# Gated delta-rule attention and causal pooling block with normalised output projection

A Trainium2 kernel in Tile, and a series of changes to it. Each change is traced through the code, then its result is given.

The kernel works through 2048 tokens in two blocks of 1024, each projected in halves of 512 columns with float32r high and low parts accumulated in PSUM. For each of four heads, `delta` builds a decayed matrix `At` for eight 128-token chunks. It inverts the 32 diagonal 32×32 blocks by forward substitution in `Ai` and `X`, assembles `Tt` through two block levels, and runs the chunk recurrence on `S`. Pooling groups share the same projection stream, and a tail multiplies the stored rows by `w_out`, adds the residual and normalises. Every step is an event with a slot number; `trace_events` traces them in slot order, ties in insertion order, and PE keeps that order. Tile supplies the semaphores and gives out the slots of each tag.

## The inputs

The reference program's inputs, by name, type and shape:

~~~text
x: float32 [1, 2048, 1024]
norm_w: float32 [1, 1024]
w_in: float32 [1, 1024, 3080]
pool_w: float32 [1, 4, 128, 128]
pool_scale: float32 [1, 512]
conv_w: float32 [1, 4, 1536]
a_log: float32 [1, 4]
dt_bias: float32 [1, 4]
dn_norm_w: float32 [1, 128]
w_out: float32 [1, 1024, 1024]
final_norm_w: float32 [1024]
~~~

## The kernel

This version passes the check below. Parts that the changes do not touch are left out, as marked.

~~~python
from contextlib import ExitStack
import concourse.bass as bass
import concourse.tile as tile
from concourse import mybir
from concourse._compat import with_exitstack
F32 = mybir.dt.float32
F32R = mybir.dt.float32r
I32 = mybir.dt.int32
AF = mybir.ActivationFunctionType
ALU = mybir.AluOpType
AX = mybir.AxisListType
P = 128
SEQ = 2048
D = 1024
KT = D // P
TB = 1024
NB = SEQ // TB
HALF = 512
NHALF = TB // HALF
NC = TB // P
NCH = HALF // P
HEADS = 4
GROUPS = 4
WINDOWS = (2, 4, 8, 16)
HALO = 16
CONV = 4
EPS = 1e-6
G = 4
BS = 32
NBLK = P // BS
COLS = BS // G
MAGIC = float(0x5F3759DF)
L_LEV, L_CH = (3.3, 2.3, 2.3, 2.3, 2.3, 2.7), (1.2, 1.2, 1.6)
L_CH0 = 3.2
L_CONV, L_SCAT, L_GAT, L_INV, L_FIN, L_POOL, L_GATE = 9, 5.5, 5.0, 28, 15.0, 12, 15
L_RB = (5.5, 4.25, 5.25, 4.25)
L_ROW, L_GROW, L_SUMS, L_DEC = 3.0, 2.5, 2, 4.0
L_KK, L_Q, L_QK, L_SPLIT, L_W = 1.5, 6.5, 1.5, 20, 30
L_ROW0, L_SQ1, L_SQB, L_X, L_GR0, L_GR, L_GCOL = (16.0, 18.0), 13.5, -40, 44, 21.5, 5.5, 2.75
PAIRED = 2
X_TAGS = (
    (("dec", 4), ("dec", 4), ("dec", 4), ("kdec", 2)),
    (("dec", 4), ("kdec", 2), ("kT", 2), ("kT", 2)),
)
WO_TAGS = ("At", "Ai", "Tt", "vT")
T_TAGS = {
    "T1": (("kT", 2), ("kT", 2), ("qT", 2), ("qT", 2)),
    "T2": (("kdec", 2), ("kdec", 2), ("sz", 2), ("sz", 2)),
    "T3": (("At",), ("Ai",), ("Tt",), ("vT",)),
}
E_PU, E_PZ, E_Q, E_K, E_V, E_Z = 0, 4, 8, 12, 16, 20
C_ID, C_CNT, C_TMP = 0, 128, 192
C_LE, C_GT, C_X0 = 192, 320, 448
C_ALL = C_X0 + BS * COLS
def host_constants():
# ... lines 56 to 60 left out
    c[:, C_GT : C_GT + P] = i[:, None] > i[None, :]
    for gi, w in enumerate(WINDOWS):
        t = np.arange(HALO)
        c[:, C_CNT + gi * HALO : C_CNT + (gi + 1) * HALO] = w / np.minimum(t + 1, w)
    x0 = np.zeros((P, COLS, BS), np.float32)
    for p in range(P):
        for ii in range(COLS):
            x0[p, ii, p // (NC * NBLK) + G * ii] = 1.0
    c[:, C_X0:] = x0.reshape(P, -1)
    return c
@with_exitstack
def hymba_kernel(
    ctx: ExitStack,
    tc: tile.TileContext,
    x: bass.AP,
    xT: bass.AP,
# ... lines 77 to 89 left out
):
    nc = tc.nc
    PSUM = bass.MemoryType.PSUM
    cp = ctx.enter_context(tc.tile_pool(name="cp", bufs=1))
    sp = ctx.enter_context(tc.tile_pool(name="sp", bufs=1))
    pp = ctx.enter_context(tc.tile_pool(name="pp", bufs=3, space=PSUM))
    pd = ctx.enter_context(tc.tile_pool(name="pd", bufs=2, space=PSUM))
    pc = ctx.enter_context(tc.tile_pool(name="pc", bufs=2, space=PSUM))
    po = ctx.enter_context(tc.tile_pool(name="po", bufs=1, space=PSUM))
    dp = ctx.enter_context(tc.tile_pool(name="dp", bufs=1, space=bass.MemoryType.DRAM))
    def st(shape, dt, tag, bufs=1):
        return sp.tile(shape, dt, tag=tag, name=tag, bufs=bufs)
    def ct(shape, dt, name):
        return cp.tile(shape, dt, tag=name, name=name)
# ... lines 104 to 141 left out
    def prepare_constants(tri):
        nc.scalar.copy(whl[:, :, 0:8], wba)
        nc.vector.tensor_tensor(out=whl[:, :, 8:16], in0=wba, in1=whl[:, :, 0:8], op=ALU.subtract)
        nc.scalar.copy(le_r, tri[:, 0])
        nc.scalar.copy(gt_r, tri[:, 1])
        nc.vector.memset(ones, 1.0)
        nc.scalar.copy(ones_r, ones)
        nc.scalar.activation(nega, nega, AF.Exp)
        nc.vector.tensor_scalar(out=nega, in0=nega, scalar1=-1.0, scalar2=None, op0=ALU.mult)
    y_dram = dp.tile([SEQ // P, P, KT, P], F32, tag="y_dram", name="y_dram")
    def rsqrt(y, v, shape):
        xh = st(shape, F32, "nr_x", 2)
        a = st(shape, F32, "nr_a", 2)
        nc.vector.tensor_scalar(
            out=y.bitcast(I32), in0=v.bitcast(I32), scalar1=-0.5, scalar2=MAGIC, op0=ALU.mult, op1=ALU.add
        )
        nc.vector.tensor_scalar(out=xh, in0=v, scalar1=-0.5, scalar2=None, op0=ALU.mult)
        for _ in range(3):
            nc.vector.tensor_tensor(out=a, in0=y, in1=y, op=ALU.mult)
            nc.vector.tensor_tensor(out=a, in0=a, in1=xh, op=ALU.mult)
            nc.vector.scalar_tensor_tensor(out=y, in0=a, scalar=1.5, in1=y, op0=ALU.add, op1=ALU.mult)
    def split_lo(eng, lo, full, hi):
        eng.tensor_tensor(out=lo, in0=full, in1=hi, op=ALU.subtract)
    def load_x(b, hf, i, env):
        t0 = b * TB + hf * HALF
        if i == 0:
            env["x"] = {}
            env["n"] = (st([P, KT, HALF], F32R, "nh", 2), st([P, KT, HALF], F32R, "nl", 2))
        env["x"][i] = xk = st([P, 2, HALF], F32, *X_TAGS[hf][i])
        step = 1 if b == 0 and hf == 0 and i == 0 else 2
        for j in range(0, 2, step):
            nc.sync.dma_start(xk[:, j : j + step], xT[:, 2 * i + j : 2 * i + j + step, t0 : t0 + HALF])
    def split_x(k, env):
        xk = env["x"][k // 2][:, k % 2]
        nh, nl = env["n"]
        nc.scalar.activation(nh[:, k], xk, AF.Copy, scale=nw[:, k : k + 1])
        nc.vector.scalar_tensor_tensor(
            out=nl[:, k], in0=xk, scalar=nw[:, k : k + 1], in1=nh[:, k], op0=ALU.mult, op1=ALU.subtract
        )
    def square_x(k, env):
        xk = env["x"][k // 2][:, k % 2]
        if k == 0:
            env["ss"] = ss = st([P, HALF], F32, "sacc", 2)
            nc.scalar.activation(ss, xk, AF.Square)
        else:
            ss = env["ss"]
            sq = st([P, HALF], F32, "acc", 3)
            nc.scalar.activation(sq, xk, AF.Square)
            eng = nc.vector if k % 2 else nc.gpsimd
            eng.tensor_tensor(out=ss, in0=ss, in1=sq, op=ALU.add)
    def row_scale(env):
        ps = pd.tile([P, HALF], F32, tag="pd", name="pss")
# ... lines 194 to 206 left out
    def broadcast(env):
        ps = pd.tile([P, HALF], F32, tag="pd", name="psr")
        nc.tensor.matmul(ps, ones, env["dg"].rearrange("p a b -> p (a b)"), start=True, stop=True)
        env["rb"] = rb = st([P, HALF], F32, "rb", 3)
        nc.scalar.copy(rb, ps)
    def gate_rows(n, hf, gt):
        nh, nl = n[hf]["n"]
        gt["psba"] = ps = pp.tile([P, HALF], F32, tag="pp", name="psba")
        for k in range(KT):
            nc.tensor.matmul(ps[0:16], whl[:, k], nh[:, k], start=(k == 0), stop=False)
            nc.tensor.matmul(ps[0:8], whl[:, k, 0:8], nl[:, k], start=False, stop=(k == KT - 1))
    def gate_scale(n, hf, gt):
        gt["ba"] = ba = st([16, HALF], F32, "ba")
        nc.vector.tensor_tensor(out=ba, in0=gt["psba"][0:16], in1=n[hf]["rb"][0:16], op=ALU.mult)
    def gate_turn(hf, gt):
        if hf == 0:
            gt["tok"] = st([P, NC, 16], F32, "batok")
        tp = pd.tile([P, NCH, 16], F32, tag="pd", name="tp")
        for j in range(NCH):
            nc.tensor.transpose(tp[:, j], gt["ba"][:, j * P : (j + 1) * P], ident[0:16, 0:16])
        nc.vector.tensor_copy(gt["tok"][:, hf * NCH : (hf + 1) * NCH], tp)
# ... lines 228 to 269 left out
    def gate_sums(gt):
        sh = [P, HEADS, NC]
        gh, gl = gt["gh"], gt["gl"]
        ps = pd.tile([P, HALF], F32, tag="pd", name="psg")
# ... lines 274 to 284 left out
    def decay(gt, h, hf):
# ... lines 286 to 301 left out
        ps = pd.tile([P, HALF], F32, tag="pd", name="psd")
# ... lines 303 to 318 left out
    def at(slot, fn, *args):
        events.append((slot, len(events), fn, args, False))
    def paced(slot, fn, *args):
        events.append((slot, len(events), fn, args, True))
    def trace_events():
        traced = nc.cur_bb.bb.instructions
        no_sync = mybir.DependencyInfo(mybir.DependencyClass.NoSync, mybir.DependencyReason.DATA)
        last = None
        for _, _, fn, args, held in sorted(events, key=lambda e: e[:2]):
            start = len(traced)
            fn(*args)
            new = traced[start:]
            for ins in new:
                if held and ins.engine != mybir.EngineType.PE:
                    tc.add_manual_dep(ins, last.name, no_sync, reason="paced")
            last = next((ins for ins in reversed(new) if ins.engine == mybir.EngineType.PE), last)
    def load_w(w, et, first):
        w["hi"] = st([P, KT, P], F32R, "wh", 3)
        w["lo"] = st([P, KT, P], F32R, "wl", 3)
        if first:
            w["raw"] = wr = st([P, KT, P], F32, *first)
            step = KT // 2
            for k in range(0, KT, step):
                nc.sync.dma_start(wr[:, k : k + step], w_in[et, :, k : k + step])
        else:
            nc.gpsimd.dma_start(w["hi"], w_in[et])
    def split_w(w, et, first, part):
        if first:
            ks = slice(part * KT // 2, (part + 1) * KT // 2)
            nc.scalar.copy(w["hi"][:, ks], w["raw"][:, ks])
            split_lo(nc.vector, w["lo"][:, ks], w["raw"][:, ks], w["hi"][:, ks])
        else:
            nc.scalar.activation(w["lo"], w["hi"].bitcast(F32), AF.Copy, scale=-1.0)
            nc.gpsimd.dma_start(w["lo"], w_in[et], accum_op=ALU.add)
    def project(u, w, n, hf, k):
        nh, nl = n[hf]["n"]
        if k == 0:
            pool, tag = (pc, "pc") if u.get("spare") else (pp, "pp")
            u["ps"] = pool.tile([P, HALF], F32, tag=tag, name="ps")
        ps = u["ps"]
        nc.tensor.matmul(ps, w["hi"][:, k], nh[:, k], start=(k == 0), stop=False)
        nc.tensor.matmul(ps, w["hi"][:, k], nl[:, k], start=False, stop=False)
        nc.tensor.matmul(ps, w["lo"][:, k], nh[:, k], start=False, stop=(k == KT - 1))
# ... lines 362 to 380 left out
    def gate(u, dst, rb):
        nc.vector.tensor_tensor(out=dst, in0=u["ps"], in1=rb, op=ALU.mult)
        nc.scalar.activation(dst, dst, AF.Silu)
    def store_y(kt, b, hf, yt):
        t0 = b * NC + hf * NCH
        nc.sync.dma_start(
            y_dram[t0 : t0 + NCH, :, kt].rearrange("t p c -> p t c"), yt.rearrange("p (t c) -> p t c", t=NCH)
        )
    def pool_mix(u, b, gi, hf, rb):
        ps = u["ps"]
        ub = st([P, HALO + HALF], F32, "u", 3)
# ... lines 392 to 414 left out
    def pool_out(u, b, gi, hf, res):
        pm = pp.tile([P, HALF], F32, tag="pp", name="pm")
        nc.tensor.matmul(pm, pw[:, gi], u["mix"], start=True, stop=True)
        yt = st([P, HALF], F32, "yt", 2)
        nc.vector.scalar_tensor_tensor(
            out=yt,
            in0=pm,
            scalar=psc[:, gi : gi + 1],
            in1=res["szp"],
            op0=ALU.mult,
            op1=ALU.mult,
        )
        store_y(gi, b, hf, yt)
    def delta(b, h, res, gt, ends, ready):
        S = state[:, h]
        e = {}
        def alloc():
            e["dec"] = gt["dec", h]
            e["kdec"] = st([P, NC, P], F32, "kdec", 2)
            e["At"] = st([P, NC, P], F32, "At", 1)
            for name in ("sqk", "sqq", "vk", "sm", "rki", "so", "f"):
                e[name] = st([P, NC], F32, name, 2)
        def transposes(src, hf):
            tp = pd.tile([P, NCH, P], F32, tag="pd", name="tp")
            for j in range(NCH):
                c = hf * NCH + j
                nc.tensor.transpose(tp[:, j], src[:, c * P : (c + 1) * P], ident)
            return tp
        def sum_squares(tp, dst, hf):
            for j in range(NCH):
                c = hf * NCH + j
                junk = st([P, P], F32, "sqj", 2)
                nc.scalar.activation(junk, tp[:, j], AF.Square, accum_out=dst[:, c : c + 1])
        def prep_k(hf):
            cs = slice(hf * NCH, (hf + 1) * NCH)
            tp = transposes(res["kT"], hf)
            sum_squares(tp, e["sqk"], hf)
            for j in range(NCH):
                c = hf * NCH + j
                nc.scalar.activation(e["kdec"][:, c], tp[:, j], AF.Copy, scale=gt["ex"][:, 1, h, c : c + 1])
            vk, sm = e["vk"], e["sm"]
            nc.vector.tensor_scalar(out=vk[:, cs], in0=e["sqk"][:, cs], scalar1=EPS, scalar2=None, op0=ALU.add)
            nc.vector.reciprocal(out=sm[:, cs], in_=vk[:, cs])
            nc.vector.tensor_tensor(out=sm[:, cs], in0=sm[:, cs], in1=gt["beta"][:, h, cs], op=ALU.mult)
        def prep_kk(hf):
            kT, At = res["kT"], e["At"]
            kk = pd.tile([P, NCH, P], F32, tag="pd", name="kk")
            for j in range(NCH):
                ck = kT[:, (hf * NCH + j) * P : (hf * NCH + j + 1) * P]
                nc.tensor.matmul(kk[:, j], ck, ck, start=True, stop=True)
            for j in range(NCH):
                c = hf * NCH + j
                nc.vector.scalar_tensor_tensor(
                    out=At[:, c],
                    in0=kk[:, j],
                    scalar=e["sm"][:, c : c + 1],
                    in1=e["dec"][:, c],
                    op0=ALU.mult,
                    op1=ALU.mult,
                )
        def scatter():
            At = e["At"]
            e["Ai"] = Ai = st([P, BS, BS], F32, "Ai")
            w = Ai[BS : 2 * BS].rearrange("p i (c s) -> p c i s", s=NBLK)
            for s in range(NBLK):
                o = BS * s
                copy = nc.scalar.copy if s % 2 else nc.vector.tensor_copy
                copy(w[:, :, :, s], At[o : o + BS, :, o : o + BS])
            nc.vector.transpose(Ai[0:BS].rearrange("p j i -> p i j"), Ai[BS : 2 * BS])
            nc.scalar.copy(Ai[2 * BS : 3 * BS], Ai[0:BS])
            nc.vector.tensor_copy(Ai[3 * BS :], Ai[0:BS])
            nc.vector.tensor_copy(Ai[BS : 2 * BS], Ai[0:BS])
            e["X"] = X = st([P, COLS, BS], F32, "X")
            nc.sync.dma_start(X, x0)
        def norms():
            nc.vector.tensor_copy(e["rki"], e["vk"])
            rsqrt(e["rki"], e["vk"], [P, NC])
            nc.vector.tensor_tensor(out=e["rki"], in0=e["rki"], in1=e["vk"], op=ALU.mult)
        def prep_q(hf):
            sum_squares(transposes(res["qT"], hf), e["sqq"], hf)
        def prep_qk(hf):
            kT, qT, dec = res["kT"], res["qT"], e["dec"]
            cs = slice(hf * NCH, (hf + 1) * NCH)
            qp = pd.tile([P, NCH, P], F32, tag="pd", name="qp")
            for j in range(NCH):
                t = slice((hf * NCH + j) * P, (hf * NCH + j + 1) * P)
                nc.tensor.matmul(qp[:, j], kT[:, t], qT[:, t], start=True, stop=True)
            nc.vector.tensor_tensor(out=dec[:, cs], in0=qp, in1=dec[:, cs], op=ALU.mult)
        def prep_v(hf):
            if hf == 0:
                e["v0"] = st([P, NC, P], F32, "v0")
            vp = transposes(res["vT"], hf)
            for j in range(NCH):
                c = hf * NCH + j
                nc.scalar.activation(e["v0"][:, c], vp[:, j], AF.Copy, scale=e["rki"][:, c : c + 1])
        def inverse(j):
            X, Ai = e["X"], e["Ai"]
            n = j // G + 1
            w = BS - 1 - j
            tmp = st([P, COLS, BS], F32, "tmp", 1)
            nc.vector.tensor_tensor(
                out=tmp[:, 0:n, 0:w],
                in0=Ai[:, j, j + 1 : BS].unsqueeze(1).to_broadcast([P, n, w]),
                in1=X[:, 0:n, j : j + 1].to_broadcast([P, n, w]),
                op=ALU.mult,
            )
            nc.vector.tensor_tensor(
                out=X[:, 0:n, j + 1 : BS], in0=X[:, 0:n, j + 1 : BS], in1=tmp[:, 0:n, 0:w], op=ALU.subtract
            )
        def gather():
            X, Ai = e["X"], e["Ai"]
            e["Tt"] = Tt = st([P, NC, P], F32, "Tt")
            nc.gpsimd.memset(Tt, 0.0)
            xc = Ai[0:BS].rearrange("p r (i g) -> p i r g", g=G)
            for g in range(G):
                copy = nc.scalar.copy if g % 2 else nc.vector.tensor_copy
                copy(xc[:, :, :, g], X[BS * g : BS * g + BS])
            nc.vector.transpose(Ai[2 * BS : 3 * BS], Ai[0:BS])
            z = Ai[2 * BS : 3 * BS].rearrange("p r (c s) -> p c r s", s=NBLK)
            for s in range(NBLK):
                o = BS * s
                copy = nc.scalar.copy if s % 2 else nc.vector.tensor_copy
                copy(Tt[o : o + BS, :, o : o + BS], z[:, :, :, s])
        def level1_t():
            Tt = e["Tt"]
            e["td"] = td = st([P, NC, BS], F32, "td")
            for s in range(0, NBLK, 2):
                o = BS * s
                nc.vector.transpose(td[o : o + BS].rearrange("p c j -> p (c j)"), Tt[o : o + BS, :, o : o + BS])
        def level1_y():
            td, At = e["td"], e["At"]
            y = pd.tile([P, NC, BS], F32, tag="pd", name="y")
            for s in range(0, NBLK, 2):
                lo, hi = BS * s, BS * s + BS
                for c in range(NC):
                    nc.tensor.matmul(
                        y[hi : hi + BS, c], At[lo:hi, c, hi : hi + BS], td[lo:hi, c], start=True, stop=True
                    )
            for hi in range(BS, P, 2 * BS):
                nc.scalar.copy(td[hi : hi + BS], y[hi : hi + BS])
        def level1_x():
            td, Tt = e["td"], e["Tt"]
            xx = pd.tile([P, NC, BS], F32, tag="pd", name="xx")
            for s in range(0, NBLK, 2):
                lo, hi = BS * s, BS * s + BS
                for c in range(NC):
                    nc.tensor.matmul(
                        xx[lo:hi, c], td[hi : hi + BS, c], Tt[hi : hi + BS, c, hi : hi + BS], start=True, stop=True
                    )
            for lo in range(0, P, 2 * BS):
                hi = lo + BS
                nc.scalar.activation(Tt[lo:hi, :, hi : hi + BS], xx[lo:hi], AF.Copy, scale=-1.0)
        def level2_t():
            Tt = e["Tt"]
            e["t11"] = t11 = st([P, NC, 64], F32, "t11")
            p1 = pd.tile([P, NC, 64], F32, tag="pd", name="p1")
            for c in range(NC):
                nc.tensor.transpose(p1[0:64, c], Tt[0:64, c, 0:64], ident[0:64, 0:64])
            nc.scalar.copy(t11[0:64], p1[0:64])
        def level2_y():
            t11, At = e["t11"], e["At"]
            p2 = pd.tile([P, NC, 64], F32, tag="pd", name="p2")
            for c in range(NC):
                nc.tensor.matmul(p2[64:128, c], At[0:64, c, 64:128], t11[0:64, c], start=True, stop=True)
            nc.scalar.copy(t11[64:128], p2[64:128])
        def level2_x():
            t11, Tt = e["t11"], e["Tt"]
            p3 = pd.tile([P, NC, 64], F32, tag="pd", name="p3")
            for c in range(NC):
                nc.tensor.matmul(p3[0:64, c], t11[64:128, c], Tt[64:128, c, 64:128], start=True, stop=True)
            nc.scalar.activation(Tt[0:64, :, 64:128], p3[0:64], AF.Copy, scale=-1.0)
        def chain_k(c):
            t = slice(c * P, (c + 1) * P)
            e["ch"] = ch = pc.tile([P, 3, P], F32, tag="pc", name="ch")
            e["ob"] = ob = po.tile([P, 2, P], F32, tag="po", name="ob")
            nc.tensor.matmul(ch[:, 0], res["kT"][:, t], S, start=True, stop=True)
            e["rho"] = rho = st([P, P], F32, "rho", 2)
            nc.vector.scalar_tensor_tensor(
# ... lines 593 to 598 left out
            )
            nc.tensor.matmul(ob[:, 0], res["qT"][:, t], S, start=True, stop=True)
            e["o1"] = o1 = st([P, P], F32, "o1", 2)
            nc.scalar.activation(o1, ob[:, 0], AF.Copy, scale=gt["ex"][:, 0, h, c : c + 1])
        def chain_u(c):
            ch = e["ch"]
            nc.tensor.matmul(ch[:, 1], e["Tt"][:, c], e["rho"], start=True, stop=True)
            e["nv"] = nv = st([P, P], F32, "nv", 2)
            nc.scalar.activation(nv, ch[:, 1], AF.Copy, scale=e["sm"][:, c : c + 1])
        def chain_s(c):
            ch, ob, nv, v0 = e["ch"], e["ob"], e["nv"], e["v0"]
            nc.tensor.matmul(ch[:, 2], e["kdec"][:, c], nv, start=True, stop=True)
            nc.vector.scalar_tensor_tensor(
                out=S, in0=S, scalar=gt["ex"][:, 2, h, c : c + 1], in1=ch[:, 2], op0=ALU.mult, op1=ALU.add
            )
            nc.tensor.matmul(ob[:, 1], e["dec"][:, c], nv, start=True, stop=True)
            nc.vector.tensor_tensor(out=v0[:, c], in0=e["o1"], in1=ob[:, 1], op=ALU.add)
            junk = st([P, P], F32, "sqj", 2)
            nc.scalar.activation(junk, v0[:, c], AF.Square, accum_out=e["so"][:, c : c + 1])
        def scale_o():
            so, f, oall = e["so"], e["f"], e["v0"]
            nc.vector.scalar_tensor_tensor(
                out=so, in0=e["sqq"], scalar=EPS * P * P, in1=so, op0=ALU.mult, op1=ALU.add
            )
            nc.vector.tensor_scalar(
                out=so, in0=so, scalar1=1.0 / P, scalar2=EPS * EPS * P, op0=ALU.mult, op1=ALU.add
            )
            rsqrt(f, so, [P, NC])
            for c in range(NC):
                nc.scalar.activation(oall[:, c], oall[:, c], AF.Copy, scale=f[:, c : c + 1])
        def finish(hf):
            op = pd.tile([P, NCH, P], F32, tag="pd", name="op")
# ... lines 631 to 633 left out
            nc.vector.scalar_tensor_tensor(
                out=yt,
                in0=op.rearrange("p a b -> p (a b)"),
                scalar=dnw[:, 0:1],
                in1=res["sz"][:, hf * HALF : (hf + 1) * HALF],
                op0=ALU.mult,
                op1=ALU.mult,
# ... lines 641 to 643 left out
        for key in ("kT", "qT", "sz"):
            assert free[key, par] <= ends["z" if key == "sz" else key[0], 0], (b, h, key)
        t0 = max(ends["k", 0] - 16, ready)
        at(t0, alloc)
        for hf in range(NHALF):
            tk = max(ends["k", hf] + L_CONV, t0 + 1 + 3 * hf, free["kdec", par])
            at(tk, prep_k, hf)
            tn = tk + 0.2
            tk = max(tk + L_KK, free["At"])
            at(tk, prep_kk, hf)
            tq = max(ends["q", hf] + L_CONV, tk + L_Q)
            at(tq, prep_q, hf)
            at(tq + L_QK, prep_qk, hf)
        at(tn, norms)
        for hf in range(NHALF):
            tv = max(ends["v", hf] + L_CONV, free["v0"] + hf, tn + 3 + hf)
            at(tv, prep_v, hf)
        ti = max(tk + 2.5, free["Ai"])
        at(ti, scatter)
        ti += L_SCAT
        for j in range(BS - 1):
            at(ti + j * L_INV / (BS - 1), inverse, j)
        ti += L_INV
        ti = max(ti, free["Tt"])
        at(ti, gather)
        ti += L_GAT
        free["Ai"] = ti
        for i, fn in enumerate((level1_t, level1_y, level1_x, level2_t, level2_y, level2_x)):
            at(ti, fn)
            ti += L_LEV[i]
            if i == 4:
                free["At"] = ti
        ti = max(ti, tv + 3)
        for c in range(NC):
            for i, fn in enumerate((chain_k, chain_u, chain_s)):
                at(ti, fn, c)
                ti += L_CH0 if c == 0 and i == 0 else L_CH[i]
        free["Tt"] = ti
        free["kdec", par] = free["kT", par] = free["qT", par] = ti
        ti = max(ti, ends["z", 1] + 4)
        at(ti, scale_o)
        at(ti + L_FIN, finish, 0)
        at(ti + L_FIN + 1, finish, 1)
        free["v0"] = free["sz", par] = ti + L_FIN + 1.5
    slot = 0
    tri = []
    at(-45, lambda: tri.append(load_constants()))
    at(-1, lambda: prepare_constants(tri[0]))
    for b in range(NB):
        n, gt = [None, None], {}
        units = []
        heads = [(h, {}) for h in range(HEADS)]
        pools = [(gi, {}) for gi in range(GROUPS)]
        tiles = []
        for gi, res in pools[:1]:
            tiles += [("pu", E_PU + gi, gi, res), ("pz", E_PZ + gi, gi, res)]
        for h, res in heads:
            kinds = (("k", E_K), ("q", E_Q), ("v", E_V), ("z", E_Z))
            tiles += [(kind, e0 + h, h, res) for kind, e0 in kinds]
        for gi, res in pools[1:]:
            tiles += [("pu", E_PU + gi, gi, res), ("pz", E_PZ + gi, gi, res)]
        order = []
        i = 0
        while i < len(tiles):
            if tiles[i][0] == "pu":
                order += [(tiles[i], 0), (tiles[i + 1], 0), (tiles[i], 1), (tiles[i + 1], 1)]
                i += 2
            else:
                order += [(tiles[i], 0), (tiles[i], 1)]
                i += 1
        for hf in range(NHALF):
            n[hf] = env = {}
            base = slot - (1 - hf) * 8 * PAIRED + 0.5
            for i in range(KT // 2):
                at(base - L_X if b else -59 + 8 * hf + i, load_x, b, hf, i, env)
            for k in range(KT):
                at(base + 0.1 + k * (8 * PAIRED - 2) / KT, split_x, k, env)
                at(base + (L_SQB if b else 4 + L_SQ1 * hf) + k * (8 * PAIRED - 2) / KT, square_x, k, env)
            base += 8 * PAIRED - 2
            base += L_ROW if b else L_ROW0[hf]
            at(base, row_scale, env)
            at(base + L_RB[b * NHALF + hf], broadcast, env)
            env["slot"] = base + L_RB[b * NHALF + hf] + 0.1
        for hf in range(NHALF):
            tg = slot + 8 * PAIRED * hf + (L_GR if b else L_GR0)
            at(tg, gate_rows, n, hf, gt)
            at(tg + L_GROW, gate_scale, n, hf, gt)
            at(tg + L_GROW + L_GCOL, gate_turn, hf, gt)
        ready = tg + L_GROW + L_GCOL + 0.1
        at(ready, gate_columns, gt)
        ready += L_GATE
        at(ready, gate_sums, gt)
        ready += L_SUMS
# ... lines 737 to 741 left out
        weights = {}
        for (kind, et, idx, res), hf in order:
            if et not in weights:
                weights[et] = {}
                first = ("qT", 2) if slot < 8 * PAIRED else None
                at(-60 + slot / 3 if first else slot - L_W, load_w, weights[et], et, first)
                at(slot - (16 if first else L_SPLIT), split_w, weights[et], et, first, 0)
                if first:
                    at(slot - 13, split_w, weights[et], et, first, 1)
# ... lines 751 to 753 left out
            slot += KT
            te = max(slot, n[hf]["slot"])
            if kind in "kqv":
                key = kind + "T"
                def evac(u=u, kind=kind, idx=idx, hf=hf, res=res, key=key, env=n[hf]):
                    if hf == 0:
                        res[key] = st([P, TB], F32, key, 1 if kind == "v" else 2)
                    conv_silu(u, "qkv".index(kind) * HEADS + idx, hf, res[key], env["rb"])
            elif kind == "z":
                def evac(u=u, hf=hf, res=res, env=n[hf]):
                    if hf == 0:
                        res["sz"] = st([P, TB], F32, "sz", 2)
                    gate(u, res["sz"][:, hf * HALF : (hf + 1) * HALF], env["rb"])
            elif kind == "pz":
                def evac(u=u, hf=hf, res=res, env=n[hf]):
                    res["szp"] = st([P, HALF], F32, "szp", 1)
                    gate(u, res["szp"], env["rb"])
            else:
                def evac(u=u, b=b, idx=idx, hf=hf, env=n[hf]):
                    pool_mix(u, b, idx, hf, env["rb"])
# ... lines 774 to 780 left out
    NP = KT // 2
    def half(hf):
        return slice(hf * HALF, (hf + 1) * HALF)
    def lower(lo, hi, src):
        nc.scalar.activation(lo, hi.bitcast(F32), AF.Copy, scale=-1.0)
        nc.gpsimd.dma_start(lo, src, accum_op=ALU.add)
    def load_wo(i, hf):
        wo["raw", i, hf] = wr = st([P, 2, HALF], F32, WO_TAGS[i])
        nc.sync.dma_start(wr, w_out[:, 2 * i : 2 * i + 2, half(hf)])
    def split_wo(i, hf):
        if i == 0:
            wo["hi"][hf] = st([P, KT, HALF], F32R, "nh", 2)
            wo["lo"][hf] = st([P, KT, HALF], F32R, "nl", 2)
        ks = slice(2 * i, 2 * i + 2)
        split(wo["hi"][hf][:, ks], wo["lo"][hf][:, ks], wo["raw", i, hf])
    def split(hi, lo, raw):
        nc.scalar.copy(hi, raw)
        split_lo(nc.vector, lo, raw, hi)
    def t_load(k, w):
        w["bd"] = bd = st([P, 2, HALF], F32, "yr1", 2)
        nc.sync.dma_start(bd, w_out[:, k : KT : NP, half(1)])
        w["a"], w["c"] = st([P, HALF], F32, "u", 3), st([P, HALF], F32, "acc" if k == 3 else "rb", 3)
        nc.sync.dma_start(w["a"], w_out[:, k, half(0)])
        nc.sync.dma_start(w["c"], w_out[:, k + NP, half(0)])
    def t_sums(k, w):
        a, b, c, d = w["a"], w["bd"][:, 0], w["c"], w["bd"][:, 1]
        minus = lambda o, x0, x1: nc.vector.tensor_tensor(out=o, in0=x0, in1=x1, op=ALU.subtract)
        minus(a, b, a)
        minus(b, d, b)
        minus(d, d, a)
        minus(c, c, d)
        w.update(T1=a, T2=d, T3=b, T4=c)
    def t_split(k, w, name):
        if name == "T4":
            hi, lo = wo["hi"][1][:, k], wo["lo"][1][:, k]
        else:
            if k % 2 == 0:
                wo["t"][name, k // 2] = tuple(st([P, 2, HALF], F32R, *T_TAGS[name][2 * j + k // 2]) for j in range(2))
            hi, lo = (t[:, k % 2] for t in wo["t"][name, k // 2])
        split(hi, lo, w[name])
    def load_fw():
        wo["fw"] = fw = st([P, D], F32, "v0")
        nc.gpsimd.dma_start(fw, final_w[None, :].to_broadcast([P, D]))
    def load_y(ti, o):
        o["hi"] = st([P, KT, P], F32R, "wh", 3)
        o["lo"] = st([P, KT, P], F32R, "wl", 3)
        nc.gpsimd.dma_start(o["hi"], y_dram[ti])
    def load_res(ti, o):
        o["x"] = xr = st([P, D], F32, "dec", 4)
        nc.sync.dma_start(xr, x[ti * P : (ti + 1) * P, :])
    def split_y(ti, o):
        lower(o["lo"], o["hi"], y_dram[ti])
    def out_mm(o, hf, k):
        if k == 0:
            o["ps", hf] = pp.tile([P, HALF], F32, tag="pp", name="pso")
        ps = o["ps", hf]
        nc.tensor.matmul(ps, o["hi"][:, k], wo["hi"][hf][:, k], start=(k == 0), stop=False)
        nc.tensor.matmul(ps, o["hi"][:, k], wo["lo"][hf][:, k], start=False, stop=False)
        nc.tensor.matmul(ps, o["lo"][:, k], wo["hi"][hf][:, k], start=False, stop=(k == KT - 1))
    def out_add(o, hf, ps, src):
        if "h" not in o:
            o["h"] = st([P, D], F32, "dec", 4)
        nc.vector.tensor_tensor(out=o["h"][:, half(hf)], in0=ps, in1=src[:, half(hf)], op=ALU.add)
        junk = st([P, HALF], F32, "t11")
        nc.scalar.activation(junk, o["h"][:, half(hf)], AF.Square, accum_out=o["s2"][:, hf : hf + 1])
    def out_norm(tis):
        n = len(tis)
        s2 = outs[tis[0]]["sq"]
        if n == 1:
            s2 = s2[:, tis[0] % 2 : tis[0] % 2 + 1]
        v = st([P, n], F32, "vo", 2)
        nc.vector.tensor_tensor(out=v, in0=s2[:, :, 0], in1=s2[:, :, 1], op=ALU.add)
        nc.vector.tensor_scalar(out=v, in0=v, scalar1=1.0 / D, scalar2=EPS, op0=ALU.mult, op1=ALU.add)
        r = st([P, n], F32, "ro", 2)
        rsqrt(r, v, [P, n])
        step = HALF if n == 1 else D
        for j, ti in enumerate(tis):
            ht = outs[ti]["h"]
            for o0 in range(0, D, step):
                cs = slice(o0, o0 + step)
                nc.vector.scalar_tensor_tensor(
                    out=ht[:, cs], in0=ht[:, cs], scalar=r[:, j : j + 1], in1=wo["fw"][:, cs], op0=ALU.mult, op1=ALU.mult
                )
                nc.sync.dma_start(out[ti * P : (ti + 1) * P, cs], ht[:, cs])
    def pair_sums(t):
        sq = st([P, 2, 2], F32, "s2o", 2)
        for j in range(2):
            outs[t + j]["sq"], outs[t + j]["s2"] = sq, sq[:, j]
    def pair_load(t, q):
        q["r1"] = st([P, KT, P], F32, "yr1", 2)
        nc.sync.dma_start(q["r1"], y_dram[t])
        for name, tag, lo in (("r21", "ps_s", 0), ("r22", "sacc", NP)):
            q[name] = st([P, NP, P], F32, tag, 2)
            nc.sync.dma_start(q[name], y_dram[t + 1][:, lo : lo + NP])
    def two(q, a, b):
        hi = st([P, KT, P], F32R, "wh", 3)
        lo = st([P, KT, P], F32R, "wl", 3)
        q[a] = (hi[:, 0:NP], lo[:, 0:NP])
        q[b] = (hi[:, NP:], lo[:, NP:])
        return hi, lo
    def pair_a(q):
        hi, lo = two(q, "A11", "A12")
        split(hi, lo, q["r1"])
    def pair_sum(q, name, a, b, op):
        q["r" + name] = s = st([P, NP, P], F32, "u", 3)
        nc.vector.tensor_tensor(out=s, in0=a, in1=b, op=op)
        return s
    def pair_b(q):
        two(q, "S2", "S1")
        s1 = pair_sum(q, "S1", q["r21"], q["r22"], ALU.add)
        s2 = pair_sum(q, "S2", s1, q["r1"][:, 0:NP], ALU.subtract)
        split(*q["S2"], s2)
        split(*q["S1"], s1)
    def pair_c(q):
        two(q, "S3", "A22")
        s4 = pair_sum(q, "S4", q["r1"][:, NP:], q["rS2"], ALU.subtract)
        s3 = pair_sum(q, "S3", q["r1"][:, 0:NP], q["r21"], ALU.subtract)
        split(*q["S3"], s3)
        split(*q["A22"], q["r22"])
        q["S4"] = (st([P, NP, P], F32R, "rb", 3), st([P, NP, P], F32R, "acc", 3))
        split(*q["S4"], s4)
    BANKS = {"A": (pp, "pp"), "B": (pp, "pp"), "C": (pd, "pd"), "D": (pc, "pc")}
    def w_part(name, k):
        if name == "T4":
            return wo["hi"][1][:, k], wo["lo"][1][:, k]
        if name[0] == "T":
            hi, lo = wo["t"][name, k // 2]
            return hi[:, k % 2], lo[:, k % 2]
        row, col = int(name[1]) - 1, int(name[2]) - 1
        return wo["hi"][col][:, row * NP + k], wo["lo"][col][:, row * NP + k]
    def pair_mm(q, bank, a, b, fresh, k):
        if fresh and k == 0:
            pool, tag = BANKS[bank]
            q[bank] = pool.tile([P, HALF], F32, tag=tag, name="ps" + bank)
        ps = q[bank]
        (ah, al), (bh, bl) = (t[:, k] for t in q[a]), w_part(b, k)
        args = dict(skip_group_check=True)
        nc.tensor.matmul(ps, ah, bh, start=(fresh and k == 0), stop=False, **args)
        nc.tensor.matmul(ps, ah, bl, start=False, stop=False, **args)
        nc.tensor.matmul(ps, al, bh, start=False, stop=(k == NP - 1), **args)
    def pair_seed(q, bank, o, ti, hf):
        if "h" not in o:
            o["h"] = st([P, D], F32, "dec", 4)
        nc.scalar.copy(o["h"][:, half(hf)], q[bank])
        nc.gpsimd.dma_start(o["h"][:, half(hf)], x[ti * P : (ti + 1) * P, half(hf)], accum_op=ALU.add)
    PRODUCTS = (
        ("A", "A11", "B11", True),
        ("C", "S1", "T1", True),
        ("B", "A12", "B21", True),
        ("A", "S2", "T2", False),
        ("C", "S4", "B22", False),
        ("D", "A22", "T4", True),
        ("A", "S3", "T3", False),
    )
    for hf in range(NHALF):
        for i in range(KT // 2):
            at(slot - 22 + 16 * hf + 0.1 * i, load_wo, i, 1 - hf)
            at(slot - 14 + 15 * hf + 3 * i, split_wo, i, 1 - hf)
    for k in range(NP):
        w = {}
        paced(slot + 6 + 6 * k, t_load, k, w)
        ts = slot + 14 + 6 * k
        paced(ts, t_sums, k, w)
        paced(ts + 0.1, t_split, k, w, "T2")
        paced(ts + 0.2, t_split, k, w, "T1")
        paced(ts + 0.3, t_split, k, w, "T3")
        paced(slot + 45 + 2 * k, t_split, k, w, "T4")
    at(slot - 10, load_fw)
    outs = [{} for _ in range(SEQ // P)]
    for ti, hf in ((0, 1), (1, 1), (0, 0), (1, 0), (2, 1), (3, 1), (2, 0), (3, 0)):
        o = outs[ti]
        if hf == 1:
            at(slot - 30, load_y, ti, o)
# ... lines 954 to 959 left out
        slot += KT
        at(slot, lambda o=o, hf=hf: out_add(o, hf, o["ps", hf], o["x"]))
        if hf == 0 and ti % 2:
            at(slot + 1, out_norm, (ti - 1, ti))
    for t in range(4, SEQ // P, 2):
        q, o1, o2 = {}, outs[t], outs[t + 1]
        paced(slot - 32, pair_load, t, q)
        paced(slot - 14, pair_a, q)
        paced(slot - 10, pair_b, q)
        paced(slot - 3, pair_c, q)
        at(slot, pair_sums, t)
        done = []
        for bank, a, b, fresh in PRODUCTS:
            for k in range(NP):
                at(slot + k, pair_mm, q, bank, a, b, fresh, k)
            slot += NP
            done.append(slot)
        paced(done[0], pair_seed, q, "A", o1, t, 0)
        paced(done[1], pair_seed, q, "C", o2, t + 1, 1)
        paced(done[3], pair_seed, q, "A", o1, t, 1)
        paced(done[5], pair_seed, q, "D", o2, t + 1, 0)
        add = lambda q, o, hf, bank: out_add(o, hf, q[bank], o["h"])
        paced(done[2] + 4, add, q, o1, 0, "B")
        paced(done[4] + 4, add, q, o1, 1, "C")
        paced(done[6], add, q, o2, 1, "A")
        paced(done[6] + 5, add, q, o2, 0, "A")
        if t == SEQ // P - 2:
            at(done[5] + 1, out_norm, (t,))
            at(done[6] + 6, out_norm, (t + 1,))
        else:
            at(done[6] + 6, out_norm, (t, t + 1))
    with tc.manual_schedule(engines={mybir.EngineType.PE}):
        trace_events()
def layout(inputs):
    import numpy as np
    f = lambda name: np.asarray(inputs[name])
    x = f("x").reshape(SEQ, D)
    w = f("w_in").reshape(D, -1)
    tiles = w[:, : 24 * P].reshape(KT, P, 24, P).transpose(2, 1, 0, 3)
    cols = lambda a: a.reshape(-1, P).T
    arrays = {
        "x": x,
        "xT": x.T.reshape(KT, P, SEQ).transpose(1, 0, 2),
        "norm_w": cols(f("norm_w")),
        "w_in": tiles,
# ... lines 1005 to 1016 left out
def kernel(**inputs):
# ... lines 1018 to 1021 left out
    for name, a in layout(inputs).items():
        arrays[f"in_{name}_dram"] = a
        args.append(
            nc.dram_tensor(f"in_{name}_dram", a.shape, mybir.dt.from_np(a.dtype), kind="ExternalInput").ap()
        )
    out = nc.dram_tensor("out_0_dram", (SEQ, D), F32, kind="ExternalOutput").ap()
    with tile.TileContext(nc, schedule_with_timeline_sim=True) as tc:
        hymba_kernel(tc, *args, out)
    r = run_bass_kernel_spmd(nc, [arrays], core_ids=[0])
    return r.results[0]["out_0_dram"].reshape(1, SEQ, D)
~~~

## The check

Each version is built for the chip and then run in the instruction-level simulator with its race detector on. The run must end, and the outputs must be finite and agree with the reference within bounds. A version can fail by a data race (a PSUM bank conflict among them), a semaphore race, a deadlock, NaN or inf, wrong values, a read of memory that it has not written, or a refusal by the build. The simulator fills memory that was never written with NaN and refuses most reads of bytes that still belong to an earlier tile. Tile gives a tile its slot at its first write; tiles of one tag take their slots in the order in which the code first writes them, while other ready work may be reordered; a deadlock over slots is found when the kernel is built.

## Change 1, to the kernel above

~~~diff
--- before.py
+++ after.py
@@ -32,7 +32,7 @@
 MAGIC = float(0x5F3759DF)
 L_LEV, L_CH = (3.3, 2.3, 2.3, 2.3, 2.3, 2.7), (1.2, 1.2, 1.6)
 L_CH0 = 3.2
-L_CONV, L_SCAT, L_GAT, L_INV, L_FIN, L_POOL, L_GATE = 9, 5.5, 5.0, 28, 15.0, 12, 15
+L_CONV, L_SCAT, L_GAT, L_INV, L_FIN, L_POOL, L_GATE = 9, 8.4, 8.4, 28, 15.0, 12, 15
 L_RB = (5.5, 4.25, 5.25, 4.25)
 L_ROW, L_GROW, L_SUMS, L_DEC = 3.0, 2.5, 2, 4.0
 L_KK, L_Q, L_QK, L_SPLIT, L_W = 1.5, 6.5, 1.5, 20, 30
@@ -521,20 +521,21 @@
             nc.vector.tensor_tensor(
                 out=X[:, 0:n, j + 1 : BS], in0=X[:, 0:n, j + 1 : BS], in1=tmp[:, 0:n, 0:w], op=ALU.subtract
             )
-        def gather():
-            X, Ai = e["X"], e["Ai"]
+        def clear():
             e["Tt"] = Tt = st([P, NC, P], F32, "Tt")
             nc.gpsimd.memset(Tt, 0.0)
-            xc = Ai[0:BS].rearrange("p r (i g) -> p i r g", g=G)
+        def gather():
+            Tt = e["Tt"]
+            inv = dp.tile([NBLK, NC, COLS, G, BS], F32, tag="inv", name="inv", bufs=2)
             for g in range(G):
-                copy = nc.scalar.copy if g % 2 else nc.vector.tensor_copy
-                copy(xc[:, :, :, g], X[BS * g : BS * g + BS])
-            nc.vector.transpose(Ai[2 * BS : 3 * BS], Ai[0:BS])
-            z = Ai[2 * BS : 3 * BS].rearrange("p r (c s) -> p c r s", s=NBLK)
+                nc.sync.dma_start(
+                    inv[:, :, :, g].rearrange("s c i r -> (s c) i r"), e["X"][g * BS : (g + 1) * BS]
+                )
             for s in range(NBLK):
                 o = BS * s
-                copy = nc.scalar.copy if s % 2 else nc.vector.tensor_copy
-                copy(Tt[o : o + BS, :, o : o + BS], z[:, :, :, s])
+                nc.sync.dma_start(
+                    Tt[o : o + BS, :, o : o + BS], inv[s].rearrange("c i g r -> (i g) c r")
+                )
         def level1_t():
             Tt = e["Tt"]
             e["td"] = td = st([P, NC, BS], F32, "td")
@@ -664,10 +665,11 @@
         for j in range(BS - 1):
             at(ti + j * L_INV / (BS - 1), inverse, j)
         ti += L_INV
-        ti = max(ti, free["Tt"])
+        at(max(ti - 3, free["Tt"]), clear)
+        ti = max(ti, free["Tt"] + 2)
         at(ti, gather)
         ti += L_GAT
-        free["Ai"] = ti
+        free["Ai"] = ti - L_GAT
         for i, fn in enumerate((level1_t, level1_y, level1_x, level2_t, level2_y, level2_x)):
             at(ti, fn)
             ti += L_LEV[i]
@@ -695,12 +697,13 @@
         heads = [(h, {}) for h in range(HEADS)]
         pools = [(gi, {}) for gi in range(GROUPS)]
         tiles = []
-        for gi, res in pools[:1]:
+        lead = 1
+        for gi, res in pools[:lead]:
             tiles += [("pu", E_PU + gi, gi, res), ("pz", E_PZ + gi, gi, res)]
         for h, res in heads:
             kinds = (("k", E_K), ("q", E_Q), ("v", E_V), ("z", E_Z))
             tiles += [(kind, e0 + h, h, res) for kind, e0 in kinds]
-        for gi, res in pools[1:]:
+        for gi, res in pools[lead:]:
             tiles += [("pu", E_PU + gi, gi, res), ("pz", E_PZ + gi, gi, res)]
         order = []
         i = 0
~~~

The change sends the solved blocks from `X` into the diagonal of `Tt` through a DRAM tile `inv`, moves the zeroing of `Tt` into `clear`, and sets `free["Ai"]` earlier. Two things are to be checked: whether the block that `gather` assigns to each partition of `X` is the block `scatter` put there in `Ai`, and whether `clear` takes the `Tt` slot without a cycle of waits.

`w = Ai[BS : 2 * BS].rearrange("p i (c s) -> p c i s", s=NBLK)` puts block (c, s) at innermost index 4c + s. The vector transpose works on 32×32 blocks and turns that index into the partition, and three copies repeat it in the other partition groups. `inverse` stays inside a partition, so partition 4c + s of `X` carries block (c, s). `gather` files `X` under `"s c i r -> (s c) i r"`, where partition p means s = p // 8 and c = p % 8. Partition 1 holds sub-block 1 of chunk 0 and is filed as sub-block 0 of chunk 1. Equality needs 3c = 7s, met only at (0, 0) and (7, 3), so 30 of 32 blocks land wrongly.

`clear` stands at `max(ti - 3, free["Tt"])`, past the previous head's chain. The old tile's last reader, the `chain_u` matmul of chunk 7, precedes it in slot order; the new tile's first PE reader, `level1_x`, follows `gather`. That slot closes no circle. The kernel runs, and `chain_u` multiplies by a `Tt` built from other chunks' blocks.

Verdict: it gives wrong values.

Result: the version gave wrong values.

~~~text
output 0 (1, 2048, 1024): relative error 2.864e-01 (under 2e-2 is asked for); farthest at (0, 1928, 87): 8.186874389648438 for 0.06302078068256378
~~~

## Change 2, to the kernel above

~~~diff
--- before.py
+++ after.py
@@ -474,16 +474,13 @@
                 )
         def scatter():
             At = e["At"]
-            e["Ai"] = Ai = st([P, BS, BS], F32, "Ai")
-            w = Ai[BS : 2 * BS].rearrange("p i (c s) -> p c i s", s=NBLK)
+            blocks = dp.tile([NBLK, NC, BS, BS], F32, tag="blocks", name="blocks", bufs=2)
             for s in range(NBLK):
                 o = BS * s
-                copy = nc.scalar.copy if s % 2 else nc.vector.tensor_copy
-                copy(w[:, :, :, s], At[o : o + BS, :, o : o + BS])
-            nc.vector.transpose(Ai[0:BS].rearrange("p j i -> p i j"), Ai[BS : 2 * BS])
-            nc.scalar.copy(Ai[2 * BS : 3 * BS], Ai[0:BS])
-            nc.vector.tensor_copy(Ai[3 * BS :], Ai[0:BS])
-            nc.vector.tensor_copy(Ai[BS : 2 * BS], Ai[0:BS])
+                nc.sync.dma_start(blocks[s].rearrange("c j r -> j c r"), At[o : o + BS, :, o : o + BS])
+            e["Ai"] = Ai = st([P, BS, BS], F32, "Ai")
+            for g in range(G):
+                nc.sync.dma_start(Ai[g * BS : (g + 1) * BS], blocks.rearrange("s c j r -> (s c) j r"))
             e["X"] = X = st([P, COLS, BS], F32, "X")
             nc.sync.dma_start(X, x0)
         def norms():
~~~

The change makes `scatter` fill `Ai` by DMA through a DRAM tile `blocks`, in place of copies and a vector transpose, and leaves `gather` alone. Two things are to be checked: whether each partition of `Ai` holds the block of `At` that `gather` expects there, and whether the row and column order within each block is the one `inverse` reads.

The new `scatter` writes `At[o : o + BS, :, o : o + BS]` to `blocks[s]` and loads each partition group of `Ai` from `blocks.rearrange("s c j r -> (s c) j r")`. With `NC` = 8, block (s, c) lands on partition 8s + c. `inverse` keeps each solution on its partition. `gather` still transposes `Ai[0:BS]`, which turns the partition number into the innermost index, and splits that index with `"p r (c s) -> p c r s"`, so it takes (c, s) from partition 4c + s. Partition 1 holds chunk 1, sub-block 0, and is copied into chunk 0, sub-block 1 of `Tt`. The two numberings meet where 7s = 3c, at (0, 0) and at c = 7, s = 3: 2 blocks of 32.

Within a block, `"c j r -> j c r"` gives `Ai[p, j, r]` the element of `At` in row o + j, column o + r. `inverse` reads `Ai[:, j, j + 1 : BS]`, row j to the right of the diagonal, so the orientation holds. The misplaced blocks stay, and `level1_x` and `chain_u` combine `Tt` blocks from the wrong chunks.

Verdict: it gives wrong values.

Result: the version gave wrong values.

~~~text
output 0 (1, 2048, 1024): relative error 2.999e-01 (under 2e-2 is asked for); farthest at (0, 943, 554): 6.438752174377441 for -2.3667593002319336
~~~

## Change 3, to the kernel above

~~~diff
--- before.py
+++ after.py
@@ -32,7 +32,7 @@
 MAGIC = float(0x5F3759DF)
 L_LEV, L_CH = (3.3, 2.3, 2.3, 2.3, 2.3, 2.7), (1.2, 1.2, 1.6)
 L_CH0 = 3.2
-L_CONV, L_SCAT, L_GAT, L_INV, L_FIN, L_POOL, L_GATE = 9, 5.5, 5.0, 28, 15.0, 12, 15
+L_CONV, L_SCAT, L_GAT, L_INV, L_FIN, L_POOL, L_GATE = 9, 8.4, 8.4, 28, 15.0, 12, 15
 L_RB = (5.5, 4.25, 5.25, 4.25)
 L_ROW, L_GROW, L_SUMS, L_DEC = 3.0, 2.5, 2, 4.0
 L_KK, L_Q, L_QK, L_SPLIT, L_W = 1.5, 6.5, 1.5, 20, 30
@@ -474,16 +474,13 @@
                 )
         def scatter():
             At = e["At"]
-            e["Ai"] = Ai = st([P, BS, BS], F32, "Ai")
-            w = Ai[BS : 2 * BS].rearrange("p i (c s) -> p c i s", s=NBLK)
+            blocks = dp.tile([NBLK, NC, BS, BS], F32, tag="blocks", name="blocks", bufs=2)
             for s in range(NBLK):
                 o = BS * s
-                copy = nc.scalar.copy if s % 2 else nc.vector.tensor_copy
-                copy(w[:, :, :, s], At[o : o + BS, :, o : o + BS])
-            nc.vector.transpose(Ai[0:BS].rearrange("p j i -> p i j"), Ai[BS : 2 * BS])
-            nc.scalar.copy(Ai[2 * BS : 3 * BS], Ai[0:BS])
-            nc.vector.tensor_copy(Ai[3 * BS :], Ai[0:BS])
-            nc.vector.tensor_copy(Ai[BS : 2 * BS], Ai[0:BS])
+                nc.sync.dma_start(blocks[s].rearrange("c j r -> j c r"), At[o : o + BS, :, o : o + BS])
+            e["Ai"] = Ai = st([P, BS, BS], F32, "Ai")
+            for g in range(G):
+                nc.sync.dma_start(Ai[g * BS : (g + 1) * BS], blocks.rearrange("s c j r -> (s c) j r"))
             e["X"] = X = st([P, COLS, BS], F32, "X")
             nc.sync.dma_start(X, x0)
         def norms():
@@ -521,20 +518,21 @@
             nc.vector.tensor_tensor(
                 out=X[:, 0:n, j + 1 : BS], in0=X[:, 0:n, j + 1 : BS], in1=tmp[:, 0:n, 0:w], op=ALU.subtract
             )
-        def gather():
-            X, Ai = e["X"], e["Ai"]
+        def clear():
             e["Tt"] = Tt = st([P, NC, P], F32, "Tt")
             nc.gpsimd.memset(Tt, 0.0)
-            xc = Ai[0:BS].rearrange("p r (i g) -> p i r g", g=G)
+        def gather():
+            Tt = e["Tt"]
+            inv = dp.tile([NBLK, NC, COLS, G, BS], F32, tag="inv", name="inv", bufs=2)
             for g in range(G):
-                copy = nc.scalar.copy if g % 2 else nc.vector.tensor_copy
-                copy(xc[:, :, :, g], X[BS * g : BS * g + BS])
-            nc.vector.transpose(Ai[2 * BS : 3 * BS], Ai[0:BS])
-            z = Ai[2 * BS : 3 * BS].rearrange("p r (c s) -> p c r s", s=NBLK)
+                nc.sync.dma_start(
+                    inv[:, :, :, g].rearrange("s c i r -> (s c) i r"), e["X"][g * BS : (g + 1) * BS]
+                )
             for s in range(NBLK):
                 o = BS * s
-                copy = nc.scalar.copy if s % 2 else nc.vector.tensor_copy
-                copy(Tt[o : o + BS, :, o : o + BS], z[:, :, :, s])
+                nc.sync.dma_start(
+                    Tt[o : o + BS, :, o : o + BS], inv[s].rearrange("c i g r -> (i g) c r")
+                )
         def level1_t():
             Tt = e["Tt"]
             e["td"] = td = st([P, NC, BS], F32, "td")
@@ -664,10 +662,11 @@
         for j in range(BS - 1):
             at(ti + j * L_INV / (BS - 1), inverse, j)
         ti += L_INV
-        ti = max(ti, free["Tt"])
+        at(max(ti - 3, free["Tt"]), clear)
+        ti = max(ti, free["Tt"] + 2)
         at(ti, gather)
         ti += L_GAT
-        free["Ai"] = ti
+        free["Ai"] = ti - L_GAT
         for i, fn in enumerate((level1_t, level1_y, level1_x, level2_t, level2_y, level2_x)):
             at(ti, fn)
             ti += L_LEV[i]
@@ -695,12 +694,13 @@
         heads = [(h, {}) for h in range(HEADS)]
         pools = [(gi, {}) for gi in range(GROUPS)]
         tiles = []
-        for gi, res in pools[:1]:
+        lead = 1
+        for gi, res in pools[:lead]:
             tiles += [("pu", E_PU + gi, gi, res), ("pz", E_PZ + gi, gi, res)]
         for h, res in heads:
             kinds = (("k", E_K), ("q", E_Q), ("v", E_V), ("z", E_Z))
             tiles += [(kind, e0 + h, h, res) for kind, e0 in kinds]
-        for gi, res in pools[1:]:
+        for gi, res in pools[lead:]:
             tiles += [("pu", E_PU + gi, gi, res), ("pz", E_PZ + gi, gi, res)]
         order = []
         i = 0
~~~

The change routes `scatter` and `gather` through DRAM tiles `blocks` and `inv`, moves the zeroing of `Tt` into `clear`, and adjusts the slot lengths. Two things are to be checked: whether `blocks` and `inv` use one order of blocks over partitions and one orientation within them, and whether the earlier `free["Ai"]` and `clear` leave the slots of `Ai` and `Tt` free of a cycle of waits.

`scatter` loads `Ai` under `"s c j r -> (s c) j r"`, so partition 8s + c of each group holds block (s, c), with `Ai[p, j, r]` taken from row o + j, column o + r of `At`. `gather` reads `X` under `"s c i r -> (s c) i r"`, again 8s + c. `x0` seeds group g, column slot ii, at index g + 4·ii, and `"c i g r -> (i g) c r"` sends it to partition o + 4i + g. Four DMAs of 32 × 8 × 32 elements fill all 32768 of `inv`; `blocks` is filled likewise. Order and orientation agree.

`gather` no longer touches `Ai`, whose last reader is `inverse(30)`, at least 28/31 of a slot before it; `free["Ai"] = ti - L_GAT` is the gather slot. The next `scatter` stands at least 2.5 slots past a `prep_kk` that is held to `free["At"]`, which is set after `level2_y`, so the reads of the single `X` precede its reload.

`clear` comes no earlier than `free["Tt"]`, past the `chain_u` matmul of chunk 7, the old tile's last reader. The new tile's first PE reader, `level1_x`, follows `gather`. Each slot is released by earlier work alone.

Verdict: it passes the check.

Result: the version passed the check.

## Change 4, to the kernel above

~~~diff
--- before.py
+++ after.py
@@ -32,7 +32,7 @@
 MAGIC = float(0x5F3759DF)
 L_LEV, L_CH = (3.3, 2.3, 2.3, 2.3, 2.3, 2.7), (1.2, 1.2, 1.6)
 L_CH0 = 3.2
-L_CONV, L_SCAT, L_GAT, L_INV, L_FIN, L_POOL, L_GATE = 9, 5.5, 5.0, 28, 15.0, 12, 15
+L_CONV, L_SCAT, L_GAT, L_INV, L_FIN, L_POOL, L_GATE = 9, 8.4, 8.4, 28, 15.0, 12, 15
 L_RB = (5.5, 4.25, 5.25, 4.25)
 L_ROW, L_GROW, L_SUMS, L_DEC = 3.0, 2.5, 2, 4.0
 L_KK, L_Q, L_QK, L_SPLIT, L_W = 1.5, 6.5, 1.5, 20, 30
@@ -474,16 +474,13 @@
                 )
         def scatter():
             At = e["At"]
-            e["Ai"] = Ai = st([P, BS, BS], F32, "Ai")
-            w = Ai[BS : 2 * BS].rearrange("p i (c s) -> p c i s", s=NBLK)
+            blocks = dp.tile([NBLK, NC, BS, BS], F32, tag="blocks", name="blocks", bufs=2)
             for s in range(NBLK):
                 o = BS * s
-                copy = nc.scalar.copy if s % 2 else nc.vector.tensor_copy
-                copy(w[:, :, :, s], At[o : o + BS, :, o : o + BS])
-            nc.vector.transpose(Ai[0:BS].rearrange("p j i -> p i j"), Ai[BS : 2 * BS])
-            nc.scalar.copy(Ai[2 * BS : 3 * BS], Ai[0:BS])
-            nc.vector.tensor_copy(Ai[3 * BS :], Ai[0:BS])
-            nc.vector.tensor_copy(Ai[BS : 2 * BS], Ai[0:BS])
+                nc.sync.dma_start(blocks[s].rearrange("c j r -> j c r"), At[o : o + BS, :, o : o + BS])
+            e["Ai"] = Ai = st([P, BS, BS], F32, "Ai")
+            for g in range(G):
+                nc.sync.dma_start(Ai[g * BS : (g + 1) * BS], blocks.rearrange("s c j r -> (s c) j r"))
             e["X"] = X = st([P, COLS, BS], F32, "X")
             nc.sync.dma_start(X, x0)
         def norms():
@@ -695,12 +692,13 @@
         heads = [(h, {}) for h in range(HEADS)]
         pools = [(gi, {}) for gi in range(GROUPS)]
         tiles = []
-        for gi, res in pools[:1]:
+        lead = 1
+        for gi, res in pools[:lead]:
             tiles += [("pu", E_PU + gi, gi, res), ("pz", E_PZ + gi, gi, res)]
         for h, res in heads:
             kinds = (("k", E_K), ("q", E_Q), ("v", E_V), ("z", E_Z))
             tiles += [(kind, e0 + h, h, res) for kind, e0 in kinds]
-        for gi, res in pools[1:]:
+        for gi, res in pools[lead:]:
             tiles += [("pu", E_PU + gi, gi, res), ("pz", E_PZ + gi, gi, res)]
         order = []
         i = 0
@@ -844,6 +842,9 @@
         junk = st([P, HALF], F32, "t11")
         nc.scalar.activation(junk, o["h"][:, half(hf)], AF.Square, accum_out=o["s2"][:, hf : hf + 1])
     def out_norm(tis):
+        out_rstd(tis)
+        out_scale(tis)
+    def out_rstd(tis):
         n = len(tis)
         s2 = outs[tis[0]]["sq"]
         if n == 1:
@@ -853,13 +854,16 @@
         nc.vector.tensor_scalar(out=v, in0=v, scalar1=1.0 / D, scalar2=EPS, op0=ALU.mult, op1=ALU.add)
         r = st([P, n], F32, "ro", 2)
         rsqrt(r, v, [P, n])
-        step = HALF if n == 1 else D
         for j, ti in enumerate(tis):
+            outs[ti]["r"] = r[:, j : j + 1]
+    def out_scale(tis):
+        step = HALF if len(tis) == 1 else D
+        for ti in tis:
             ht = outs[ti]["h"]
             for o0 in range(0, D, step):
                 cs = slice(o0, o0 + step)
                 nc.vector.scalar_tensor_tensor(
-                    out=ht[:, cs], in0=ht[:, cs], scalar=r[:, j : j + 1], in1=wo["fw"][:, cs], op0=ALU.mult, op1=ALU.mult
+                    out=ht[:, cs], in0=ht[:, cs], scalar=outs[ti]["r"], in1=wo["fw"][:, cs], op0=ALU.mult, op1=ALU.mult
                 )
                 nc.sync.dma_start(out[ti * P : (ti + 1) * P, cs], ht[:, cs])
     def pair_sums(t):
@@ -932,6 +936,8 @@
         ("D", "A22", "T4", True),
         ("A", "S3", "T3", False),
     )
+    M3, M4 = PRODUCTS[4:6]
+    LAST = PRODUCTS[:4] + (M4, M3) + PRODUCTS[6:]
     for hf in range(NHALF):
         for i in range(KT // 2):
             at(slot - 22 + 16 * hf + 0.1 * i, load_wo, i, 1 - hf)
@@ -969,7 +975,8 @@
         paced(slot - 3, pair_c, q)
         at(slot, pair_sums, t)
         done = []
-        for bank, a, b, fresh in PRODUCTS:
+        last = t == SEQ // P - 2
+        for bank, a, b, fresh in LAST if last else PRODUCTS:
             for k in range(NP):
                 at(slot + k, pair_mm, q, bank, a, b, fresh, k)
             slot += NP
@@ -977,15 +984,18 @@
         paced(done[0], pair_seed, q, "A", o1, t, 0)
         paced(done[1], pair_seed, q, "C", o2, t + 1, 1)
         paced(done[3], pair_seed, q, "A", o1, t, 1)
-        paced(done[5], pair_seed, q, "D", o2, t + 1, 0)
+        seed_d, add_c = (done[4], done[5]) if last else (done[5], done[4] + 4)
+        paced(seed_d, pair_seed, q, "D", o2, t + 1, 0)
         add = lambda q, o, hf, bank: out_add(o, hf, q[bank], o["h"])
         paced(done[2] + 4, add, q, o1, 0, "B")
-        paced(done[4] + 4, add, q, o1, 1, "C")
+        paced(add_c, add, q, o1, 1, "C")
+        if last:
+            paced(done[5] + 2, out_rstd, (t,))
         paced(done[6], add, q, o2, 1, "A")
-        paced(done[6] + 5, add, q, o2, 0, "A")
-        if t == SEQ // P - 2:
-            at(done[5] + 1, out_norm, (t,))
-            at(done[6] + 6, out_norm, (t + 1,))
+        paced(done[6] + (0 if last else 5), add, q, o2, 0, "A")
+        if last:
+            paced(done[6] + 1, out_scale, (t,))
+            paced(done[6] + 2, out_norm, (t + 1,))
         else:
             at(done[6] + 6, out_norm, (t, t + 1))
     with tc.manual_schedule(engines={mybir.EngineType.PE}):
~~~

The change fills `Ai` by DMA through `blocks`, splits `out_norm` into `out_rstd` and `out_scale`, and reorders the last pair's products. Two things are to be checked: whether banks `C` and `D` hold all their products at the slots where `add_c` and `seed_d` read them, and whether the order of blocks over the partitions of `Ai` is the one `gather` unpacks.

For the last pair `LAST` runs `M4`, which is `("D", "A22", "T4", True)`, as its fifth product and `M3`, `("C", "S4", "B22", False)`, as its sixth. Each takes `NP` = 4 slots. `seed_d` is `done[4]`, the end of `D`'s only product, and `add_c` is `done[5]`, the end of `C`'s second. The first `C` product was seeded from at `done[1]`. `out_rstd` at `done[5] + 2` follows both `out_add` calls of `o1`, at `done[2] + 4` and `done[5]`. Both banks are complete when read.

`scatter` loads `Ai` from `blocks.rearrange("s c j r -> (s c) j r")`, which puts block (s, c) on partition 8s + c. `gather` is unchanged: it transposes `Ai[0:BS]` and splits the old partition number with `"p r (c s) -> p c r s"`, taking (c, s) from 4c + s. Partition 8 holds sub-block 1 of chunk 0 and is copied to sub-block 0 of chunk 2. The numberings agree only where 7s = 3c, for 2 blocks of 32. `Tt` gets inverses of other blocks, and every head's `chain_u` uses them.

Verdict: it gives wrong values.

Result: the version gave wrong values.

~~~text
output 0 (1, 2048, 1024): relative error 2.999e-01 (under 2e-2 is asked for); farthest at (0, 943, 554): 6.438752174377441 for -2.36676287651062
~~~
